# A change to a kernel

A Trainium2 kernel in raw Bass. Each change is traced through the code before it is run; then its result is given, and at the end why.

## The inputs

From the reference program:

~~~python
D_MODEL = 1024
BATCH = 1
SEQ = 1024
DEPTH = 1
HG_HEADS = 8
HG_KEY = 128
HG_VAL = D_MODEL // HG_HEADS
HG_FDIM = HG_HEADS * HG_KEY
HG_VDIM = HG_HEADS * HG_VAL
HG_CHUNK = 64
ATT_GROUPS = ((128, 1), (512, 4), (2048, 16))
N_GROUPS = 3
ATT_HEADS = 8
ATT_HEAD_DIM = 64
ATT_DIM = ATT_HEADS * ATT_HEAD_DIM
ROPE_THETA = 10000.0
N_BRANCH = 2
NORM_EPS = 1e-6
IN_SIZES = (HG_FDIM, HG_FDIM, HG_VDIM, HG_VDIM, 3 * N_GROUPS * ATT_DIM, ATT_DIM, N_BRANCH * D_MODEL)
IN_COLS = HG_FDIM * 2 + HG_VDIM * 2 + 3 * N_GROUPS * ATT_DIM + ATT_DIM + N_BRANCH * D_MODEL
IN_SPLITS = (HG_FDIM, 2 * HG_FDIM, 2 * HG_FDIM + HG_VDIM, 2 * HG_FDIM + 2 * HG_VDIM,
             2 * HG_FDIM + 2 * HG_VDIM + 3 * N_GROUPS * ATT_DIM,
             2 * HG_FDIM + 2 * HG_VDIM + 3 * N_GROUPS * ATT_DIM + ATT_DIM)
kernel_name = "hybrid_hgrn2_dilated_attn_gated_merge"
_drawn_inputs = setup_inputs
def setup_inputs(seed: int = 0) -> dict:
    key = jax.random.key(seed)
    ks = jax.random.split(key, 12)
    x = jax.random.normal(ks[0], (BATCH, SEQ, D_MODEL), jnp.float32)
    offsets = jax.random.randint(ks[1], (BATCH, 1), 0, 4096, dtype=jnp.int32)
    positions = offsets + jnp.arange(SEQ, dtype=jnp.int32)[None, :]
    norm_w = 1.0 + 0.02 * jax.random.normal(ks[2], (DEPTH, D_MODEL), jnp.float32)
    w_in = jax.random.normal(ks[3], (DEPTH, D_MODEL, IN_COLS), jnp.float32) * D_MODEL ** -0.5
    lb_logits = 0.5 * jax.random.normal(ks[4], (DEPTH + 1, HG_FDIM), jnp.float32)
    hgrn_norm_w = 1.0 + 0.02 * jax.random.normal(ks[5], (DEPTH, HG_VAL), jnp.float32)
    w_branch_a = jax.random.normal(ks[6], (DEPTH, HG_VDIM, D_MODEL), jnp.float32) * HG_VDIM ** -0.5
    w_branch_b = jax.random.normal(ks[7], (DEPTH, ATT_DIM, D_MODEL), jnp.float32) * ATT_DIM ** -0.5
    w_out = jax.random.normal(ks[8], (DEPTH, D_MODEL, D_MODEL), jnp.float32) * D_MODEL ** -0.5
    final_norm_w = 1.0 + 0.02 * jax.random.normal(ks[9], (D_MODEL,), jnp.float32)
    return {"x": x, "positions": positions, "norm_w": norm_w, "w_in": w_in, "lb_logits": lb_logits,
            "hgrn_norm_w": hgrn_norm_w, "w_branch_a": w_branch_a, "w_branch_b": w_branch_b,
            "w_out": w_out, "final_norm_w": final_norm_w}
def setup_inputs(seed=0):
    import zlib
    import numpy as np
    out = dict(_drawn_inputs(seed))
    spreads = {}
    factors = {'norm_w': 5.93, 'lb_logits': 3.166, 'hgrn_norm_w': 23.616, 'final_norm_w': 8.113}
    for name, (base, spread) in spreads.items():
        noise = np.random.default_rng([zlib.crc32(name.encode()), seed]).standard_normal(out[name].shape)
        drawn = base * np.exp(spread * noise) if base else spread * noise
        out[name] = __import__('jax').numpy.asarray(drawn.astype(out[name].dtype))
    for name, factor in factors.items():
        out[name] = (out[name] * factor).astype(out[name].dtype)
    return out
~~~

## The kernel

This version passes the check below. Parts that the changes do not touch are left out, as marked.

~~~python
import numpy as np
from contextlib import ExitStack
import concourse.bass as bass
from concourse import mybir
P = 128
D_MODEL = 1024
SEQ = 1024
KT = D_MODEL // P
HEADS = 8
NB = SEQ // P
HALF = SEQ // 2
GROUPS = 3
DILATIONS = (1, 4, 16)
PAIRS = 4
EDIM = 64
HG_CHUNKS = 6
AT_CHUNKS = 10
N_HG = HEADS * HG_CHUNKS
N_AT = PAIRS * AT_CHUNKS
N_IN = N_HG + N_AT
LEVELS = (64, 32, 16, 8, 4, 2)
EPS = 1e-6
NEG = -1e30
ROPE_THETA = 10000.0
TINY = 2.0 ** -64
def chunk_columns():
    hq, hf, hi, hg = (n * D_MODEL for n in range(4))
# ... lines 28 to 51 left out
    after = np.where(s >= i, 0.0, NEG)
# ... lines 53 to 67 left out
def build(nc, d, out):
# ... lines 69 to 74 left out
    with ctx:
        sem = lambda name: ctx.enter_context(nc.semaphore(name))
        top = [0]
        def place(name, shape, dt=f32):
            n = int(np.prod(shape[1:])) * {f32: 4, f32r: 4, i32: 4, bf16: 2, u8: 1}[dt]
            t = nc.alloc_sbuf_tensor_at(name, shape, dt, offset=top[0])
            top[0] += (n + 31) // 32 * 32
            assert top[0] <= nc.sbuf_usable_end // 32 * 32, (name, top[0])
            return t
        top[0] = (nc.sbuf_base + 31) // 32 * 32
        ident = place("ident", [P, P])
        col = place("col", [P, 4])
        norm_w = place("norm_w", [P, KT])
        w_stage = [place(f"w_stage{s}", [P, KT, P]) for s in range(2)]
        w_hi = [place(f"w_hi{s}", [P, KT, P], f32r) for s in range(2)]
        w_lo = [place(f"w_lo{s}", [P, KT, P], f32r) for s in range(2)]
# ... lines 91 to 100 left out
        h_hi = place("h_hi", [P, KT, SEQ], f32r)
        h_lo = place("h_lo", [P, KT, SEQ], f32r)
        phase_base = top[0]
        level_mask = place("level_mask", [P, 6, HALF], u8)
        reset = place("reset", [P, SEQ])
# ... lines 106 to 112 stand in the diff
        bb = place("bb", [P, SEQ])
        qq = place("qq", [P, SEQ])
        vt = place("vt", [P, SEQ])
        vv = place("vv", [P, NB, P])
# ... lines 117 to 119 left out
        q_lv = [place(f"q_lv{s}", [P, HALF]) for s in range(2)]
# ... lines 121 to 123 left out
        q_in = place("q_in", [P, SEQ])
        late_base = top[0]
        k_out = place("k_out", [P, SEQ])
        k_tok = place("k_tok", [P, NB, P])
# ... lines 128 to 135 stand in the diff
        x_sq = lf
        level_in, mask_t_in, sel_in = gg, vv, vv
        pos_in, turns, less = vt, o_sq, o_a
        top[0] = phase_base
        qk_hi = [[place(f"qk_hi{g}{s}", [P, SEQ], f32r) for s in range(2)] for g in range(GROUPS)]
# ... lines 141 to 146 left out
        pt = [place(f"pt{s}", [P, HALF]) for s in range(2)]
# ... lines 148 to 151 left out
        junk = place("junk", [P, 2, 2 * P])
        rejoin = top[0]
# ... lines 154 to 156 left out
        top[0] = rejoin
        m_rows = place("m_rows", [2, GROUPS, SEQ])
        oa_hi, oa_lo = h_hi, h_lo
        top[0] = phase_base
        ob_hi = place("ob_hi", [P, PAIRS, SEQ], f32r)
        ob_lo = place("ob_lo", [P, PAIRS, SEQ], f32r)
        mg_hi = place("mg_hi", [P, KT, SEQ], f32r)
        mg_lo = place("mg_lo", [P, KT, SEQ], f32r)
        wq_hi = place("wq_hi", [P, KT, 2 * P], f32r)
        wq_lo = place("wq_lo", [P, KT, 2 * P], f32r)
        part = place("part", [P, SEQ])
        o_stat = place("o_stat", [P, 3, NB])
        g_in = [cos_t, sin_t]
        br_in = [cos_t, sin_t, zz[0], zz[1]]
        top[0] = phase_base
        yy = place("yy", [P, NB, D_MODEL])
        fnw = part
        z_ps = [ctx.enter_context(nc.psum_tensor(f"z_ps{s}", [P, HALF], f32)) for s in range(2)]
        pa, pb, pc = (ctx.enter_context(nc.psum_tensor(n, [P, 2, HALF], f32)) for n in ("pa", "pb", "pc"))
# ... lines 176 to 179 left out
        const_in, lb_loaded, hg_loaded, pos_loaded, mask_loaded = (sem(n) for n in ("const_in", "lb_loaded", "hg_loaded", "pos_loaded", "mask_loaded"))
        x_loaded = [sem(f"x_loaded{t}") for t in range(NB)]
        ss_act, ss_dve, rms_done, rs_done, xn_done = (sem(n) for n in ("ss_act", "ss_dve", "rms_done", "rs_done", "xn_done"))
        xt_made, h_hi_done, h_lo_done = sem("xt_made"), sem("h_hi_done"), sem("h_lo_done")
        w_loaded = [sem(f"w_loaded{s}") for s in range(2)]
        w_hi_done, w_lo_done = sem("w_hi_done"), sem("w_lo_done")
        z_made = [sem(f"z_made{s}") for s in range(2)]
        z_taken = [sem(f"z_taken{s}") for s in range(2)]
        mask_done = sem("mask_done")
        lb_step, init_done = sem("lb_step"), sem("init_done")
        f_done, k_done, ln_done, b_done = sem("f_done"), sem("k_done"), sem("ln_done"), sem("b_done")
        eb_done, d_done, e_done = sem("eb_done"), sem("d_done"), sem("e_done")
        q_in_done, k_one_done, lv_done = sem("q_in_done"), sem("k_one_done"), sem("lv_done")
        k_out_done, kt_made, kt_taken = sem("k_out_done"), sem("kt_made"), sem("kt_taken")
        vt_made, v_taken, upd_made = sem("vt_made"), sem("v_taken"), sem("upd_made")
# ... lines 195 to 201 stand in the diff
        swapped, rope_a, rope_b, rope_sum = sem("swapped"), sem("rope_a"), sem("rope_b"), sem("rope_sum")
        qk_hi_done, qk_lo_done = sem("qk_hi_done"), sem("qk_lo_done")
        avt_made, av_taken = sem("avt_made"), sem("av_taken")
        mx_made, mx_taken, mt_made, mt_taken = sem("mx_made"), sem("mx_taken"), sem("mt_made"), sem("mt_taken")
        m_stored, m_loaded, mj_done, shift_done = sem("m_stored"), sem("m_loaded"), sem("mj_done"), sem("shift_done")
        st_made, pt_done, pu_made = sem("st_made"), sem("pt_done"), sem("pu_made")
        ob_taken = sem("ob_taken")
        den_ln, den_done, den_ag, ob_done, ob_stored = sem("den_ln"), sem("den_done"), sem("den_ag"), sem("ob_done"), sem("ob_stored")
        br_loaded = [sem(f"br_loaded{s}") for s in range(4)]
        br_hi_done, br_lo_done = sem("br_hi_done"), sem("br_lo_done")
        g_loaded = [sem(f"g_loaded{s}") for s in range(2)]
        ya_done, yb_done, mg_sum, mg_hi_done, mg_lo_done = sem("ya_done"), sem("yb_done"), sem("mg_sum"), sem("mg_hi_done"), sem("mg_lo_done")
        y_loaded = [sem(f"y_loaded{t}") for t in range(NB)]
        fnw_loaded = sem("fnw_loaded")
        qa_made, qa_taken, pb_made, pb_taken = sem("qa_made"), sem("qa_taken"), sem("pb_made"), sem("pb_taken")
        oss_done, orms_done, ors2_done, out_done = sem("oss_done"), sem("orms_done"), sem("ors2_done"), sem("out_done")
        out_stored = sem("out_stored")
        block = ctx.enter_context(nc.Block())
        ACT_SQUARES, DVE_SQUARES = (0, 2, 6, 7), (1, 3, 4, 5)
        first = lambda i: isinstance(i, int) and i == 0
        def value(eng, v):
            return v if isinstance(v, int) else eng.to_reg(v)
# ... lines 224 to 227 left out
        SUM_AFTER = [1, 3, 5, 7, 9, 11, 13, 15, 16, 17, 18, 19]
        SUM_SLOTS = {3: (0,), 4: (1,), 5: (2,), 6: (3,), 7: (4,), 8: (5,), 9: (6,), 10: (7, 8), 11: (9, 10), 12: (11,)}
        N_SUMS = len(SUM_AFTER)
        ROPE_STEPS = 22
        MASKS = 10
        N_BR = HEADS + PAIRS
        N_UNIT_HG = 2 + len(LEVELS)
# ... lines 235 to 240 stand in the diff
            if g == 1:
                return [(2 * m, 0, 2), (2 * m + 1, 256, 1)]
            return [(4 * m + c, P * c, 1) for c in range(4)]
# ... lines 244 to 250 left out
        def _(sp):
# ... lines 252 to 311 left out
            def attention(i, prev, cur):
                for c in range(AT_CHUNKS):
# ... lines 314 to 353 left out
                    if prev and cur and c == 8:
                        done = value(sp, 2 * i)
                        sp.wait_ge(const_in, 48)
                        sp.wait_ge(ob_done, done)
# ... lines 358 to 363 left out
            for t in range(N_BR - 1):
# ... lines 365 to 367 left out
                sp.dma_start(br_in[t % 4][:], src).then_inc(br_loaded[t % 4], 16)
            sp.wait_ge(br_lo_done, N_BR - 1)
            for j in range(KT):
# ... lines 371 to 377 stand in the diff
            for c in range(6):
                sp.wait_ge(w_lo_done, N_IN + 16 + c + 1)
                load_stage(N_IN + 16 + c + 2, c % 2)
                if c == 0:
# ... lines 382 to 388 stand in the diff
                sp.dma_start(out[P * t:P * (t + 1), :], yy[:, t, :]).then_inc(out_stored, 16)
            sp.wait_ge(out_stored, 16 * NB)
        @block.gpsimd
        def _(pool):
            for t in k_lv:
                nc.gpsimd.memset(t[:], 0.0).then_inc(init_done, 1)
            nc.gpsimd.memset(inv128[:], 1.0 / P).then_inc(init_done, 1)
            steps = [0]
            def link(ins):
                steps[0] += 1
                ins.then_inc(rope_step, 1)
                pool.wait_ge(rope_step, steps[0])
            pool.wait_ge(const_in, 48)
            pool.wait_ge(pos_loaded, 16)
            link(nc.gpsimd.tensor_copy(cos_t[:], pos_in[:].bitcast(i32)))
            link(nc.gpsimd.tensor_scalar(cos_t[:], cos_t[:], col[:, 0:1], None, ALU.mult))
# ... lines 405 to 408 left out
            pool.wait_ge(xt_made, 2 * KT)
# ... lines 410 to 434 left out
        def _(pe):
            def x_transpose(u):
# ... lines 437 to 439 left out
                for t in range(4):
                    last = nc.tensor.transpose((pa, pb)[u // 2 % 2][:, u % 2, P * t:P * (t + 1)],
# ... lines 442 to 444 left out
            for hf in range(2):
# ... lines 446 to 450 left out
                for k in range(KT):
# ... lines 452 to 454 left out
                    last = nc.tensor.matmul(z_ps[hf][:], w_lo[0][:, k, :], h_hi[:, k, t], start=False, stop=k == KT - 1)
# ... lines 456 to 458 left out
            def project(n, s, hf):
# ... lines 460 to 463 left out
                for k in range(KT):
                    nc.tensor.matmul(z_ps[hf][:], w_hi[s][:, k, :], h_hi[:, k, t], start=k == 0, stop=False)
                    nc.tensor.matmul(z_ps[hf][:], w_hi[s][:, k, :], h_lo[:, k, t], start=False, stop=False)
                    last = nc.tensor.matmul(z_ps[hf][:], w_lo[s][:, k, :], h_hi[:, k, t], start=False, stop=k == KT - 1)
                last.then_inc(z_made[hf], 1)
            def level_product(i, j):
# ... lines 470 to 478 left out
                for c in range(NB):
# ... lines 480 to 484 left out
                    if 2 <= j < 4:
                        span = LEVELS[j - 2]
                        for g in range(64 // span):
                            last = nc.tensor.matmul(dst[2 * span * g:2 * span * g + span, 64 * c + span * g:64 * c + span * (g + 1)],
# ... lines 489 to 491 left out
                    last = nc.tensor.matmul(dst[:, 64 * c:64 * c + 64], k_side, q_side, start=True, stop=True)
                last.then_inc(lvl_made, 1)
            def hgrn_cur(i, slot):
                if slot == 5:
# ... lines 496 to 498 left out
                    for c in range(NB):
                        last = nc.tensor.transpose(pa[:, c // 4, P * (c % 4):P * (c % 4 + 1)], k_out[:, P * c:P * c + P], ident[:])
# ... lines 501 to 505 left out
                if slot == 7:
# ... lines 507 to 509 left out
                    for c in range(NB):
                        last = nc.tensor.transpose(pa[:, c // 4, P * (c % 4):P * (c % 4 + 1)], vt[:, P * c:P * c + P], ident[:])
                    last.then_inc(vt_made, 1)
                if slot == 9:
                    pe.wait_ge(v_taken, i * 2 + 2)
                    if not isinstance(i, int) or i > 0:
                        pe.wait_ge(on_done, i)
                    for c in range(NB - 1):
                        last = nc.tensor.matmul(pc[:, c // 4, P * (c % 4):P * (c % 4 + 1)], k_tok[:, c, :], vv[:, c, :], start=True, stop=True)
                    last.then_inc(upd_made, 1)
            def hgrn_tail(i, slot):
                if slot == 1:
                    pe.wait_ge(lvl_taken, i * N_UNIT_HG)
                    pe.wait_ge(s_done, i * 7)
                    for c in range(NB):
                        o = pc[:, c // 4, P * (c % 4):P * (c % 4 + 1)]
                        last = nc.tensor.matmul(o, vv[:, c, :], scores[:, c, :], start=True, stop=c == 0)
                        if c:
# ... lines 528 to 536 stand in the diff
                for slot in range(2 * HG_CHUNKS):
                    if cur:
                        if not first(i) or slot >= 2:
                            project(i * HG_CHUNKS + slot // 2, slot // 2 % 2, slot % 2)
                        hgrn_cur(i, slot)
                    if prev:
                        hgrn_tail(i, slot)
            hgrn(0, False, True)
            with pe.Fori(1, HEADS) as i:
                hgrn(i, True, True)
# ... lines 547 to 553 stand in the diff
                pe.wait_ge(qk_hi_done, i * 6 + 2 * g + 2)
# ... lines 555 to 561 stand in the diff
                g, h, m = UNITS[u]
                rows = slice(EDIM * h, EDIM * (h + 1))
                base = (i - 1) * N_UNITS
                if u == 0:
# ... lines 566 to 575 left out
                mask = twice(mask_b[:, 3 * P:], 4) if g == 2 else mask_b[:, 0:cols] if cols == 3 * P else twice(mask_b[:, 0:2 * P], 2)
                nc.tensor.matmul(bank, ident_b[:], mask, start=True, stop=False)
# ... lines 578 to 580 left out
                for blk, at, n in units:
                    dst = pb[:, u % 2, at:at + P * n]
                    ks, qs = slice(P * blk, P * blk + P), slice(P * blk, P * (blk + n))
                    if g == 2:
                        last = nc.tensor.matmul(dst, qk_full[1][rows, ks], qk_full[0][rows, qs], start=False, stop=blk == units[-1][0])
# ... lines 586 to 592 left out
                    last = nc.tensor.matmul(dst, sel[:, h, :], row, start=False, stop=blk == units[-1][0])
                last.then_inc(st_made, 1)
            def weighted(i, u):
# ... lines 596 to 598 left out
                for blk, at, n in unit_keys(g, m):
                    for q in range(n):
# ... lines 601 to 603 left out
                        if opens:
                            k = (2 * g + h) * 2 + bank
                            if k >= 2:
                                pe.wait_ge(ob_taken, made + k - 1)
                        last = nc.tensor.matmul(pc[:, bank, P * ((blk + q) % 4):P * ((blk + q) % 4 + 1)], vb[:, g, blk, EDIM * h:EDIM * h + P],
                                                pt[u % 2][:, at + P * q:at + P * q + P], start=opens, stop=closes)
                last.then_inc(pu_made, 1)
            def attention(i, prev, cur):
                for slot in range(2 * AT_CHUNKS):
                    c = slot // 2
                    if cur:
                        project(N_HG + i * AT_CHUNKS + c, c % 2, slot % 2)
                    if first(i):
# ... lines 617 to 619 left out
                    if prev:
                        for u in UNIT_SLOTS.get(slot, ()):
                            scores_t(i, u)
                            if u:
                                weighted(i, u - 1)
                        if slot == 11:
# ... lines 626 to 640 stand in the diff
                        if prev:
                            pe.wait_ge(ob_taken, summed)
                        nc.tensor.transpose(pc[0:2 * GROUPS * NB, 0, 0:P], m_all[:], ident[:]).then_inc(mt_made, 1)
                    if cur and slot in (14, 16, 18):
# ... lines 645 to 649 left out
                        for b in range(NB):
                            last = nc.tensor.transpose(pb[:, b // 4, P * (b % 4):P * (b % 4 + 1)], v_t[:, P * b:P * b + P], ident[:])
                        last.then_inc(avt_made, 1)
            def branch(j, b, hf, ks=None):
                n = N_IN + 2 * j + b
                src_hi, src_lo = ((oa_hi, oa_lo), (ob_hi, ob_lo))[b]
                kt = (HEADS, PAIRS)[b]
                t = slice(HALF * hf, HALF * (hf + 1))
                dst = z_ps[hf][:] if b == 0 else pa[:, hf, :]
                for k in ks or range(kt):
                    if j == 0:
                        pe.wait_ge(br_lo_done, HEADS * b + k + 1)
                    if k == 0:
                        pe.wait_ge(w_lo_done, n + 1)
                        pe.wait_ge(z_taken[hf], n - b if j == 0 else n)
                    nc.tensor.matmul(dst, w_hi[b][:, k, :], src_hi[:, k, t], start=k == 0, stop=False)
                    nc.tensor.matmul(dst, w_hi[b][:, k, :], src_lo[:, k, t], start=False, stop=False)
                    last = nc.tensor.matmul(dst, w_lo[b][:, k, :], src_hi[:, k, t], start=False, stop=k == kt - 1)
                if k == kt - 1:
                    last.then_inc(z_made[hf], 1)
# ... lines 670 to 675 left out
            for hf in range(2):
                branch(0, 1, hf, (PAIRS - 1,))
            for j in range(1, KT):
                for b in range(2):
                    for hf in range(2):
                        branch(j, b, hf)
            def out_product(dst, t, w_h, w_l, cols, ks=range(KT)):
                tt = slice(P * t, P * t + P)
                for k in ks:
                    nc.tensor.matmul(dst, mg_hi[:, k, tt], w_h[:, k, cols], start=k == 0, stop=False)
                    nc.tensor.matmul(dst, mg_hi[:, k, tt], w_l[:, k, cols], start=False, stop=False)
                    last = nc.tensor.matmul(dst, mg_lo[:, k, tt], w_h[:, k, cols], start=False, stop=k == KT - 1)
# ... lines 688 to 704 stand in the diff
                if t == 2:
                    pe.wait_ge(qa_taken, NB)
# ... lines 707 to 712 stand in the diff
            act.wait_ge(const_in, 48)
            def square(t):
                act.wait_ge(x_loaded[t], 16)
                if t:
                    act.wait_ge(ss_act, ACT_SQUARES.index(t))
                nc.scalar.activation(x_sq[:], x_in[:, t, :], ACT.Square, accum_out=x_ss[:, t:t + 1]).then_inc(ss_act, 1)
            def normalise(hf):
                ts = slice(4 * hf, 4 * hf + 4)
                act.wait_ge(ss_act, 2 * hf + 2)
                act.wait_ge(ss_dve, 2 * hf + 2)
                nc.scalar.activation(x_rms[:, ts], x_ss[:, ts], ACT.Sqrt, scale=1.0 / D_MODEL, bias=col[:, 2:3]).then_inc(rms_done, 1)
                act.wait_ge(rs_done, hf + 1)
                for t in (4 * hf + 2, 4 * hf + 3):
                    nc.scalar.activation(x_in[:, t, :], x_in[:, t, :], ACT.Copy, scale=x_rs[:, t:t + 1]).then_inc(xn_done, 1)
            def take_x(u):
                k, hf = u % KT, u // KT
                act.wait_ge(xt_made, u + 1)
                nc.scalar.activation(h_hi[:, k, HALF * hf:HALF * (hf + 1)], (pa, pb)[u // 2 % 2][:, u % 2, :], ACT.Copy,
                                     scale=norm_w[:, k:k + 1]).then_inc(h_hi_done, 1)
            def split_hi(n, s):
                if not isinstance(n, int) or n >= 2:
                    act.wait_ge(z_made[1], n - 1)
                act.wait_ge(w_loaded[s], w_count(n, s))
                nc.scalar.activation(w_hi[s][:], w_stage[s][:], ACT.Copy).then_inc(w_hi_done, 1)
            def w_count(n, s):
                return 16 * (n // 2 + 1) if isinstance(n, int) else (n - s) * 8 + 16
            def take(n, hf, dst, func, **kw):
                act.wait_ge(z_made[hf], n + 1)
                nc.scalar.activation(dst[:, HALF * hf:HALF * (hf + 1)], z_ps[hf][:], func, **kw).then_inc(z_taken[hf], 1)
# ... lines 742 to 745 left out
            for u in range(KT):
                take_x(u)
                if u in (3, 7):
                    square(6 + u // 7)
# ... lines 750 to 757 stand in the diff
            def hgrn_cur(i, slot):
                if slot == 2:
                    act.wait_ge(f_done, i + 1)
                    nc.scalar.activation(lf[:], ff[:], ACT.Ln).then_inc(ln_done, 1)
                if slot == 3:
                    act.wait_ge(b_done, i + 1)
                    nc.scalar.activation(eb[:], bb[:], ACT.Exp).then_inc(eb_done, 1)
                if 4 <= slot <= 10:
                    level_exp(i, slot - 4)
                if slot == 6:
                    act.wait_ge(kt_made, i + 1)
                    for hf in range(2):
                        nc.scalar.activation(k_tok[:, 4 * hf:4 * hf + 4, :], pa[:, hf, :].rearrange("p (c k) -> p c k", k=P), ACT.Copy).then_inc(kt_taken, 1)
                if slot == 8:
                    act.wait_ge(vt_made, i + 1)
                    for hf in range(2):
                        nc.scalar.activation(vv[:, 4 * hf:4 * hf + 4, :], pa[:, hf, :].rearrange("p (c k) -> p c k", k=P), ACT.Copy).then_inc(v_taken, 1)
# ... lines 775 to 782 stand in the diff
                        nc.scalar.activation(o_rs[:, HALF * hf:HALF * (hf + 1)], pa[:, hf, :], ACT.Ln, bias=col[:, 2:3]).then_inc(ms_ln, 1)
                    act.wait_ge(ms_ln, i * 2)
                    nc.scalar.activation(o_rs[:], o_rs[:], ACT.Exp, scale=-0.5).then_inc(ors_done, 1)
            evacs = ((ff, ACT.Sigmoid), (qq, ACT.Silu), (vt, ACT.Copy), (gg, ACT.Silu), (gate[0], ACT.Sigmoid), (gate[1], ACT.Sigmoid))
            def hgrn(i, prev, cur):
                for slot in range(2 * HG_CHUNKS):
# ... lines 789 to 794 stand in the diff
                        hgrn_cur(i, slot)
                        if first(i) and slot == 4:
                            act.wait_ge(rope_step, 1)
                        if first(i) and slot == 6:
# ... lines 799 to 810 left out
            def attention(i, prev, cur):
                for slot in range(2 * AT_CHUNKS):
# ... lines 813 to 848 left out
                    if cur:
# ... lines 850 to 853 left out
                        elif c < 9:
# ... lines 855 to 861 left out
                            w = HALF // r
                            dst = v_t[:].rearrange("p (r i) -> p r i", r=r)[:, :, w * hf:w * (hf + 1)]
                            nc.scalar.activation(dst, z_ps[hf][:].rearrange("p (i r) -> p r i", r=r), ACT.Copy).then_inc(z_taken[hf], 1)
# ... lines 865 to 868 left out
                    if prev:
                        for u in UNIT_SLOTS.get(slot, ()):
# ... lines 871 to 874 left out
                            nc.scalar.activation(pt[u % 2][:, 0:cols], pb[:, u % 2, 0:cols], ACT.Exp).then_inc(pt_done, 1)
                    if not cur:
                        if 1 <= slot < N_BR:
# ... lines 878 to 884 stand in the diff
                        nc.scalar.activation(m_t[:], pc[0:2 * GROUPS * NB, 0, 0:P], ACT.Copy, scale=-1.0).then_inc(mt_taken, 1)
            def branch_hi(t):
                if t == 0:
                    act.wait_ge(z_made[1], N_IN)
                if t == HEADS:
                    act.wait_ge(st_made, (PAIRS - 1) * N_UNITS + 16)
                if t == N_BR - 1:
# ... lines 892 to 897 left out
                nc.scalar.activation(dst, src[:], ACT.Copy).then_inc(br_hi_done, 1)
# ... lines 899 to 908 left out
            branch_hi(N_BR - 1)
            def split_out_hi(n):
                c = n - N_IN - 16
                act.wait_ge(w_loaded[n % 2], w_count(n, n % 2))
                if c == 2:
                    act.wait_ge(z_made[1], N_IN + 16)
                dst = wq_hi if c < 2 else oa_hi
                nc.scalar.activation(dst[:, :, P * c:P * c + P], w_stage[n % 2][:], ACT.Copy).then_inc(w_hi_done, 1)
            for j in range(KT):
                for b in range(2):
                    n = N_IN + 2 * j + b + 1
                    if N_IN + 1 < n < N_IN + 16:
                        branch_w_hi(n)
                    elif n >= N_IN + 16:
# ... lines 923 to 930 stand in the diff
                act.wait_ge(pb_taken, 2 * t + 2)
                nc.scalar.activation(g_in[0][:], yy[:, t, :], ACT.Square, accum_out=o_stat[:, 0, t:t + 1]).then_inc(oss_done, 1)
                act.wait_ge(oss_done, t + 1)
                nc.scalar.activation(o_stat[:, 1, t:t + 1], o_stat[:, 0, t:t + 1], ACT.Sqrt, scale=1.0 / D_MODEL, bias=col[:, 2:3]).then_inc(orms_done, 1)
        @block.vector
        def _(dve):
            dve.wait_ge(lb_loaded, 16)
            nc.vector.tensor_tensor(lb[:, 0, :], lb_in[:, 0, :], lb_in[:, 1, :], ALU.max).then_inc(lb_step, 1)
            dve.wait_ge(lb_step, 1)
            for r in range(2):
                nc.vector.tensor_tensor(lb[:, 1 + r, :], lb_in[:, r, :], lb[:, 0, :], ALU.subtract).then_inc(lb_step, 1)
            dve.wait_ge(const_in, 48)
            def split_lo(n, s):
                dve.wait_ge(w_hi_done, n + 1)
                nc.vector.tensor_tensor(w_lo[s][:], w_stage[s][:], w_hi[s][:].bitcast(f32), ALU.subtract).then_inc(w_lo_done, 1)
            def square(t):
# ... lines 947 to 950 left out
                nc.vector.tensor_tensor_reduce(out=dd[1][:], in0=x_in[:, t, :], in1=x_in[:, t, :], scale=1.0, scalar=0.0,
                                               op0=ALU.mult, op1=ALU.add, accum_out=x_ss[:, t:t + 1]).then_inc(ss_dve, 1)
            square(1)
            square(3)
            for hf in range(2):
                ts = slice(4 * hf, 4 * hf + 4)
                dve.wait_ge(rms_done, hf + 1)
                nc.vector.reciprocal(x_rs[:, ts], x_rms[:, ts]).then_inc(rs_done, 1)
                dve.wait_ge(rs_done, hf + 1)
                for t in (4 * hf, 4 * hf + 1):
                    nc.vector.tensor_scalar(x_in[:, t, :], x_in[:, t, :], x_rs[:, t:t + 1], None, ALU.mult).then_inc(xn_done, 1)
                if hf == 0:
                    split_lo(0, 0)
                for u in range(KT * hf, KT * hf + KT):
                    k, ts = u % KT, slice(HALF * hf, HALF * (hf + 1))
                    dve.wait_ge(h_hi_done, u + 1)
                    nc.vector.scalar_tensor_tensor(h_lo[:, k, ts], (pa, pb)[u // 2 % 2][:, u % 2, :], norm_w[:, k:k + 1],
# ... lines 968 to 984 stand in the diff
                if u == 0:
                    b = bb[:].rearrange("p (c t) -> p c t", t=P)
                    nc.vector.tensor_tensor(dd[0][:].rearrange("p (c t) -> p c t", t=P), b[:, :, P - 1:P].to_broadcast([P, NB, P]), b, ALU.subtract).then_inc(d_done, 1)
                    return
                span = LEVELS[u - 1]
                n = HALF // span
# ... lines 991 to 993 left out
                nc.vector.tensor_tensor(dst[:, 0], b[:, :, 1, :], mid, ALU.subtract)
                nc.vector.tensor_tensor(dst[:, 1], mid, b[:, :, 0, :], ALU.subtract).then_inc(d_done, 1)
            def level_factors(i, u):
                dve.wait_ge(e_done, i * 7 + u + 1)
                if u == 0:
                    nc.vector.tensor_tensor(k_out[:], kk[:], ee[0][:], ALU.mult).then_inc(k_out_done, 1)
# ... lines 1000 to 1008 left out
            def pick(i, j):
# ... lines 1010 to 1015 left out
                if 2 <= j < 4:
                    for g in range(64 // span):
                        rows = slice(2 * span * g, 2 * span * g + span)
                        dst = scores[rows, :, 2 * span * g + span:2 * span * (g + 1)]
                        src = pb[rows, j % 2, :].rearrange("p (c t) -> p c t", t=64)[:, :, span * g:span * (g + 1)]
                        last = nc.vector.tensor_copy(dst, src)
# ... lines 1022 to 1025 left out
                mask = level_mask[:, j if j < 2 else j - 2, :].rearrange("p (n l) -> p n l", l=span)
                nc.vector.copy_predicated(dst, mask, src).then_inc(lvl_taken, 1)
            def hgrn_cur(i, slot):
# ... lines 1029 to 1059 left out
                elif slot >= 7:
                    pick(i, slot - 5)
                if slot == 10:
                    dve.wait_ge(upd_made, i + 1)
                    for c in range(1, NB):
                        src = pc[:, (c - 1) // 4, P * ((c - 1) % 4):P * ((c - 1) % 4 + 1)]
                        if c == 1:
                            nc.vector.tensor_copy(state[:, c, :], src).then_inc(s_done, 1)
                        else:
                            dve.wait_ge(s_done, i * 7 + c - 1)
                            nc.vector.scalar_tensor_tensor(state[:, c, :], state[:, c - 1, :], eb[:, P * c - 1:P * c], src, ALU.mult, ALU.add).then_inc(s_done, 1)
# ... lines 1071 to 1076 stand in the diff
                        dve.wait_ge(oa_stored, 16 * i - 16)
                    for hf in range(2):
                        t = slice(HALF * hf, HALF * (hf + 1))
                        last = nc.vector.tensor_tensor(o_a[:, t], pc[:, hf, :], o_rs[:, t], ALU.mult)
# ... lines 1081 to 1090 stand in the diff
                        hgrn_cur(i, slot)
            hgrn(0, False, True)
            dve.wait_ge(rope_step, ROPE_STEPS)
            with dve.Fori(1, HEADS) as i:
                hgrn(i, True, True)
            def row_max(i, g, m, h):
                u = 2 * (g * 4 + m) + h
                todo = max_queries(g, m)
                for k, (blk, at, before) in enumerate(todo):
                    lo, w = (at, 2 * P) if before else (at if g == 2 else at + P, P)
                    mask = mask_n[:, 2 * P:] if g == 2 else mask_n[:, 2 * P - w:2 * P]
                    at_m = (h * GROUPS + g) * NB + blk
                    done = max_count(u) + k
                    made, written = value(dve, i * 20 + u + 1), value(dve, i * N_MAX + done - 1)
                    dve.wait_ge(mask_done, MASKS)
                    if k == 0:
# ... lines 1107 to 1113 stand in the diff
                    c, hf = slot // 2, slot % 2
                    n = N_HG + i * AT_CHUNKS + c
                    if prev:
                        for k in SUM_SLOTS.get(slot, ()):
                            g, h, b = k // 4, k // 2 % 2, k % 2
                            dve.wait_ge(pu_made, (i - 1) * N_UNITS + SUM_AFTER[k] + 1)
                            if g == 0:
                                nc.vector.tensor_copy(acc[h][:, HALF * b:HALF * (b + 1)], pc[:, b, :]).then_inc(ob_taken, 1)
                            else:
                                r = DILATIONS[g]
                                dst = by_residue(acc[h][:], g)[:, r // 2 * b:r // 2 * (b + 1), :]
                                dve.wait_ge(ob_taken, (i - 1) * N_SUMS + k)
                                nc.vector.tensor_tensor(dst, pc[:, b, :].rearrange("p (r i) -> p r i", r=r // 2), dst, ALU.add).then_inc(ob_taken, 1)
                    if cur and hf == 0:
                        split_lo(n + 1, (c + 1) % 2)
                    if first(i):
# ... lines 1130 to 1170 left out
                    if prev and slot == 14:
# ... lines 1172 to 1176 left out
                        for h in range(2):
                            rows = slice(EDIM * h, EDIM * (h + 1))
                            nc.vector.tensor_tensor(o_b[rows, :], acc[h][rows, :], r_den[rows, :], ALU.mult).then_inc(ob_done, 1)
            def branch_lo(t):
                dve.wait_ge(br_hi_done, t + 1)
                lo, hi = (oa_lo[:, t, :], oa_hi[:, t, :]) if t < HEADS else (ob_lo[:, t - HEADS, :], ob_hi[:, t - HEADS, :])
# ... lines 1183 to 1193 left out
            branch_lo(N_BR - 1)
            dve.wait_ge(br_lo_done, N_BR)
            def split_out_lo(n):
                c = n - N_IN - 16
                dve.wait_ge(w_hi_done, n + 1)
                hi, lo = (wq_hi, wq_lo) if c < 2 else (oa_hi, oa_lo)
                cols = slice(P * c, P * c + P)
                nc.vector.tensor_tensor(lo[:, :, cols], w_stage[n % 2][:], hi[:, :, cols].bitcast(f32), ALU.subtract).then_inc(w_lo_done, 1)
            for j in range(KT):
                for b in range(2):
                    n = N_IN + 2 * j + b
                    if N_IN + 1 < n + 1 < N_IN + 16:
                        branch_w_lo(n + 1)
                    elif n + 1 >= N_IN + 16:
# ... lines 1208 to 1214 stand in the diff
                        if b == 0:
                            nc.vector.tensor_tensor(part[:, t], z_ps[hf][:], g_in[0][:, t], ALU.mult).then_inc(z_taken[hf], 1)
                        else:
                            nc.vector.tensor_tensor(g_in[1][:, t], pa[:, hf, :], g_in[1][:, t], ALU.mult).then_inc(z_taken[hf], 1)
# ... lines 1219 to 1228 stand in the diff
                nc.vector.tensor_tensor(yy[:, t, 0:2 * P], (z_ps[t % 4][:, 0:2 * P] if t % 4 < 2 else pb[:, t % 2, 0:2 * P]), yy[:, t, 0:2 * P], ALU.add).then_inc(qa_taken, 1)
                if t < 6:
                    split_out_lo(N_IN + 18 + t)
            dve.wait_ge(fnw_loaded, 16)
            for t in range(NB + 1):
                if t < NB:
                    src = (pc, pa, pb)[t % 3]
                    dve.wait_ge(pb_made, 2 * t + 1)
                    nc.vector.tensor_tensor(yy[:, t, 2 * P:6 * P], src[:, 0, :], yy[:, t, 2 * P:6 * P], ALU.add).then_inc(pb_taken, 1)
                    dve.wait_ge(pb_made, 2 * t + 2)
                    nc.vector.tensor_tensor(yy[:, t, 6 * P:], src[:, 1, 0:2 * P], yy[:, t, 6 * P:], ALU.add).then_inc(pb_taken, 1)
                if t:
                    dve.wait_ge(orms_done, t)
                    nc.vector.reciprocal(o_stat[:, 2, t - 1:t], o_stat[:, 1, t - 1:t]).then_inc(ors2_done, 1)
                    dve.wait_ge(ors2_done, t)
                    nc.vector.scalar_tensor_tensor(yy[:, t - 1, :], yy[:, t - 1, :], o_stat[:, 2, t - 1:t], fnw[:], ALU.mult, ALU.mult).then_inc(out_done, 1)
# ... lines 1245 to 1268 left out
~~~

## The check

Each version is built for the chip and then run in the instruction-level simulator with its race detector on. The run must end, and the outputs must be finite and agree with the reference within bounds. A version can fail by a data race, a semaphore race, a deadlock, NaN or inf, wrong values, a read of memory that it has not written, or a refusal by the build. The simulator fills memory that was never written with NaN and refuses most reads of bytes that still belong to an earlier tile.

## Change 1, to the kernel above

~~~diff
--- before.py
+++ after.py
@@ -106,7 +106,7 @@
         lb_in = place("lb_in", [P, 2, HEADS])
         lb = place("lb", [P, 6, HEADS])
         hgw = place("hgw", [P, 1])
-        inv128 = place("inv128", [P, P])
+        inv128 = place("inv128", [P, P], f32r)
         ff = place("ff", [P, SEQ])
         kk = place("kk", [P, SEQ])
         lf = place("lf", [P, SEQ])
@@ -128,8 +128,12 @@
         scores = place("scores", [P, NB, P])
         state = place("state", [P, NB, P])
         o_sq = place("o_sq", [P, SEQ])
+        sq_at = top[0]
         o_rs = place("o_rs", [P, SEQ])
         o_a = place("o_a", [P, SEQ])
+        top[0] = sq_at
+        sq_lo = place("sq_lo", [P, SEQ], f32r)
+        sq_hi = place("sq_hi", [P, SEQ], f32r)
         gate = [place(f"gate{s}", [P, SEQ]) for s in range(2)]
         top[0] = late_base
         x_in = place("x_in", [P, NB, D_MODEL])
@@ -195,7 +199,7 @@
         lvl_made, lvl_taken, s_done = sem("lvl_made"), sem("lvl_taken"), sem("s_done")
         pv_made, sq_done, ms_made, ms_ln = sem("pv_made"), sem("sq_done"), sem("ms_made"), sem("ms_ln")
         ors_done, on_done, oa_done = sem("ors_done"), sem("on_done"), sem("oa_done")
-        oa_stored = sem("oa_stored")
+        sq_lo_done, oa_stored = sem("sq_lo_done"), sem("oa_stored")
         gate_stored = [sem(f"gate_stored{s}") for s in range(2)]
         rope_step, sin_done = sem("rope_step"), sem("sin_done")
         vb_done = sem("vb_done")
@@ -235,6 +239,7 @@
         MAX_SLOTS = {8 + u: ((u // 4, u % 4),) for u in range(8)} | {16: ((2, 0), (2, 1))}
         N_MAX = 2 * GROUPS * NB
         max_count = lambda u: 2 * u if u <= 16 else 32 + 4 * (u - 16)
+        max_bank = lambda g, m: pc if (g, m) == (2, 1) else pa
         def unit_keys(g, m):
             if g == 0:
                 return [(c, 256 * (c - 2 * m), 2 if c < NB - 1 else 1) for c in (2 * m, 2 * m + 1)]
@@ -371,7 +376,7 @@
                 n = N_IN + 2 * j
                 for c in range(2):
                     if j:
-                        sp.wait_ge(mg_sum, j)
+                        sp.wait_ge(mg_sum, 2 * j)
                     sp.dma_start(g_in[c][:], gate_d[c, j]).then_inc(g_loaded[c], 16)
                     sp.wait_ge(w_lo_done, n + c + 1)
                     load_stage(n + c + 2, c)
@@ -382,7 +387,7 @@
                     sp.wait_ge(z_made[1], N_IN + 16)
                     for t in range(NB):
                         sp.dma_start(yy[:, t, :], d["x"][P * t:P * (t + 1), :]).then_inc(y_loaded[t], 16)
-                    sp.wait_ge(mg_lo_done, KT)
+                    sp.wait_ge(mg_lo_done, 2 * KT)
                     sp.dma_start(fnw[:], d["final_norm_w"].to_broadcast([P, D_MODEL])).then_inc(fnw_loaded, 16)
             for t in range(NB):
                 sp.wait_ge(out_done, t + 1)
@@ -528,9 +533,11 @@
                             last = nc.tensor.matmul(o, state[:, c, :], q_in[:, P * c:P * c + P], start=False, stop=True)
                     last.then_inc(pv_made, 1)
                 if slot == 3:
-                    pe.wait_ge(sq_done, i * 2)
+                    pe.wait_ge(sq_lo_done, i)
                     for hf in range(2):
-                        last = nc.tensor.matmul(pa[:, hf, :], inv128[:], o_sq[:, HALF * hf:HALF * (hf + 1)], start=True, stop=True)
+                        t = slice(HALF * hf, HALF * (hf + 1))
+                        nc.tensor.matmul(pa[:, hf, :], inv128[:], sq_hi[:, t], start=True, stop=False)
+                        last = nc.tensor.matmul(pa[:, hf, :], inv128[:], sq_lo[:, t], start=False, stop=True)
                     last.then_inc(ms_made, 1)
             pe.wait_ge(init_done, 3)
             def hgrn(i, prev, cur):
@@ -547,7 +554,10 @@
             def maxima(i, g, m, h):
                 u = 2 * (g * 4 + m) + h
                 rows = slice(EDIM * h, EDIM * (h + 1))
-                if u >= 2:
+                if max_bank(g, m) is pc:
+                    if not first(i):
+                        pe.wait_ge(ob_taken, i * N_SUMS)
+                elif u >= 2:
                     pe.wait_ge(mx_taken, i * N_MAX + max_count(u - 1))
                 elif not first(i):
                     pe.wait_ge(mx_taken, i * N_MAX)
@@ -555,7 +565,7 @@
                 for blk, at, before in max_queries(g, m):
                     lo = blk - 1 if before else blk
                     at += 0 if before or g == 2 else P
-                    last = nc.tensor.matmul(pa[:, h, at:at + P * (blk + 1 - lo)], qk_hi[g][0][rows, P * blk:P * blk + P],
+                    last = nc.tensor.matmul(max_bank(g, m)[:, h, at:at + P * (blk + 1 - lo)], qk_hi[g][0][rows, P * blk:P * blk + P],
                                             qk_hi[g][1][rows, P * lo:P * blk + P], start=True, stop=True)
                 last.then_inc(mx_made, 1)
             def scores_t(i, u):
@@ -626,15 +636,17 @@
                             weighted(i, N_UNITS - 1)
                     if not cur:
                         for hf in range(2):
-                            if 3 <= slot < 3 + HEADS:
+                            if 3 <= slot < 9:
                                 branch(0, 0, hf, (slot - 3,))
-                            elif 3 + HEADS <= slot < 2 + N_BR:
-                                branch(0, 1, hf, (slot - 3 - HEADS,))
+                            elif slot == 12:
+                                branch(0, 0, hf, (6, 7))
+                            elif slot == 13:
+                                branch(0, 1, hf, (0, 1, 2))
                     if cur:
                         for g, m in MAX_SLOTS.get(slot, ()):
                             for h in range(2):
                                 maxima(i, g, m, h)
-                    if cur and slot == 18:
+                    if cur and slot == 17:
                         maxed, summed = value(pe, i * N_MAX + N_MAX), value(pe, i * N_SUMS)
                         pe.wait_ge(const_in, 48)
                         pe.wait_ge(mx_taken, maxed)
@@ -688,17 +700,19 @@
                 return last
             quarter = slice(0, 2 * P)
             pe.wait_ge(w_lo_done, N_IN + 18)
-            pe.wait_ge(mg_lo_done, KT - 1)
+            pe.wait_ge(mg_lo_done, 2 * KT - 2)
             qa_bank = (z_ps[0][:, quarter], z_ps[1][:, quarter], pb[:, 0, quarter], pb[:, 1, quarter])
             for t in range(2):
                 pe.wait_ge(z_taken[t], N_IN + 16)
                 out_product(qa_bank[t], t, wq_hi, wq_lo, quarter, range(KT - 1))
-            pe.wait_ge(mg_lo_done, KT)
+            pe.wait_ge(mg_lo_done, 2 * KT - 1)
             for t in range(NB):
+                if t == 4:
+                    pe.wait_ge(mg_lo_done, 2 * KT)
                 if t >= 4:
                     pe.wait_ge(qa_taken, t - 3)
                 out_product(qa_bank[t % 4], t, wq_hi, wq_lo, quarter, range(KT - 1 if t < 2 else 0, KT)).then_inc(qa_made, 1)
-            pe.wait_ge(w_lo_done, N_IN + 24)
+            pe.wait_ge(w_lo_done, N_IN + 22)
             pe.wait_ge(ob_taken, N_SUMS * PAIRS)
             for t in range(NB):
                 dst = (pc, pa, pb)[t % 3]
@@ -707,6 +721,8 @@
                 if t >= 3:
                     pe.wait_ge(pb_taken, 2 * t - 4)
                 out_product(dst[:, 0, :], t, oa_hi, oa_lo, slice(2 * P, 6 * P)).then_inc(pb_made, 1)
+                if t == 0:
+                    pe.wait_ge(w_lo_done, N_IN + 24)
                 out_product(dst[:, 1, 0:2 * P], t, oa_hi, oa_lo, slice(6 * P, 8 * P)).then_inc(pb_made, 1)
         @block.scalar
         def _(act):
@@ -750,8 +766,6 @@
             normalise(1)
             for u in range(KT, 2 * KT):
                 take_x(u)
-            act.wait_ge(lb_step, 3)
-            nc.scalar.activation(lb[:, 1:3, :], lb[:, 1:3, :], ACT.Exp).then_inc(lb_step, 1)
             def level_exp(i, u):
                 act.wait_ge(d_done, i * 7 + u + 1)
                 nc.scalar.activation(ee[u % 2][:], dd[u % 2][:], ACT.Exp).then_inc(e_done, 1)
@@ -775,8 +789,12 @@
             def hgrn_tail(i, slot):
                 if slot == 2:
                     act.wait_ge(pv_made, i)
+                    if not isinstance(i, int) or i > 1:
+                        act.wait_ge(oa_stored, 16 * i - 16)
                     for hf in range(2):
-                        nc.scalar.activation(o_sq[:, HALF * hf:HALF * (hf + 1)], pc[:, hf, :], ACT.Square).then_inc(sq_done, 1)
+                        t = slice(HALF * hf, HALF * (hf + 1))
+                        nc.scalar.activation(sq_hi[:, t], pc[:, hf, :], ACT.Square)
+                        nc.scalar.activation(o_sq[:, t], pc[:, hf, :], ACT.Square).then_inc(sq_done, 1)
                 if slot == 4:
                     act.wait_ge(ms_made, i)
                     for hf in range(2):
@@ -789,6 +807,9 @@
                     c, hf = slot // 2, slot % 2
                     if cur and hf == 0:
                         split_hi(i * HG_CHUNKS + c + 1, (c + 1) % 2)
+                    if first(i) and slot == 0:
+                        act.wait_ge(lb_step, 3)
+                        nc.scalar.activation(lb[:, 1:3, :], lb[:, 1:3, :], ACT.Exp).then_inc(lb_step, 1)
                     if prev:
                         hgrn_tail(i, slot)
                     if cur:
@@ -878,7 +899,7 @@
                             branch_hi(slot - 1)
                         if slot == 12:
                             branch_w_hi(N_IN + 1)
-                    if cur and slot == 18:
+                    if cur and slot == 17:
                         act.wait_ge(mt_made, i + 1)
                         if prev:
                             act.wait_ge(m_stored, 16 * i)
@@ -923,8 +944,10 @@
                         split_out_hi(n)
                 if j == KT - 1:
                     split_out_hi(N_IN + 17)
-                act.wait_ge(mg_sum, j + 1)
-                nc.scalar.activation(mg_hi[:, j, :], part[:], ACT.Copy).then_inc(mg_hi_done, 1)
+                for hf in range(2):
+                    t = slice(HALF * hf, HALF * (hf + 1))
+                    act.wait_ge(mg_sum, 2 * j + hf + 1)
+                    nc.scalar.activation(mg_hi[:, j, t], part[:, t], ACT.Copy).then_inc(mg_hi_done, 1)
             for c in range(2, 8):
                 split_out_hi(N_IN + 16 + c)
             for t in range(NB):
@@ -968,17 +991,6 @@
                                                    h_hi[:, k, ts].bitcast(f32), ALU.mult, ALU.subtract).then_inc(h_lo_done, 1)
                     if u in (3, 7):
                         square(4 + u // 7)
-            dve.wait_ge(lb_step, 4)
-            nc.vector.tensor_tensor(lb[:, 3, :], lb[:, 1, :], lb[:, 2, :], ALU.add).then_inc(lb_step, 1)
-            dve.wait_ge(lb_step, 5)
-            nc.vector.reciprocal(lb[:, 3, :], lb[:, 3, :]).then_inc(lb_step, 1)
-            dve.wait_ge(lb_step, 6)
-            nc.vector.tensor_tensor(lb[:, 4, :], lb[:, 1, :], lb[:, 3, :], ALU.mult).then_inc(lb_step, 1)
-            dve.wait_ge(lb_step, 7)
-            nc.vector.tensor_scalar(lb[:, 5, :], lb[:, 4, :], -1.0, 1.0, ALU.mult, ALU.add).then_inc(lb_step, 1)
-            dve.wait_ge(lb_step, 8)
-            nc.vector.tensor_scalar(lb[:, 4, :], lb[:, 4, :], TINY, None, ALU.max).then_inc(lb_step, 1)
-            dve.wait_ge(lb_step, 9)
             dve.wait_ge(hg_loaded, 32)
             dve.wait_ge(init_done, 3)
             def exponents(i, u):
@@ -1071,6 +1083,9 @@
             def hgrn_tail(i, slot):
                 if slot == 0:
                     pick(i - 1, N_UNIT_HG - 1)
+                if slot == 3:
+                    dve.wait_ge(sq_done, 2 * i)
+                    nc.vector.tensor_tensor(sq_lo[:], o_sq[:], sq_hi[:].bitcast(f32), ALU.subtract).then_inc(sq_lo_done, 1)
                 if slot == 5:
                     dve.wait_ge(ors_done, i)
                     if not isinstance(i, int) or i > 1:
@@ -1081,10 +1096,24 @@
                     last.then_inc(on_done, 1)
                     dve.wait_ge(on_done, i)
                     nc.vector.scalar_tensor_tensor(o_a[:], o_a[:], hgw[:], gg[:], ALU.mult, ALU.mult).then_inc(oa_done, 1)
+            def lower_bound():
+                dve.wait_ge(lb_step, 4)
+                nc.vector.tensor_tensor(lb[:, 3, :], lb[:, 1, :], lb[:, 2, :], ALU.add).then_inc(lb_step, 1)
+                dve.wait_ge(lb_step, 5)
+                nc.vector.reciprocal(lb[:, 3, :], lb[:, 3, :]).then_inc(lb_step, 1)
+                dve.wait_ge(lb_step, 6)
+                nc.vector.tensor_tensor(lb[:, 4, :], lb[:, 1, :], lb[:, 3, :], ALU.mult).then_inc(lb_step, 1)
+                dve.wait_ge(lb_step, 7)
+                nc.vector.tensor_scalar(lb[:, 5, :], lb[:, 4, :], -1.0, 1.0, ALU.mult, ALU.add).then_inc(lb_step, 1)
+                dve.wait_ge(lb_step, 8)
+                nc.vector.tensor_scalar(lb[:, 4, :], lb[:, 4, :], TINY, None, ALU.max).then_inc(lb_step, 1)
+                dve.wait_ge(lb_step, 9)
             def hgrn(i, prev, cur):
                 for slot in range(2 * HG_CHUNKS):
                     if cur and slot % 2 == 0:
                         split_lo(i * HG_CHUNKS + slot // 2 + 1, (slot // 2 + 1) % 2)
+                    if first(i) and slot == 0:
+                        lower_bound()
                     if prev:
                         hgrn_tail(i, slot)
                     if cur:
@@ -1107,7 +1136,7 @@
                         dve.wait_ge(mx_made, made)
                     if not first(i) or done >= 2:
                         dve.wait_ge(mx_taken, written)
-                    nc.vector.tensor_tensor_reduce(out=junk[:, done % 2, 0:w], in0=pa[:, h, lo:lo + w], in1=mask, scale=1.0, scalar=NEG,
+                    nc.vector.tensor_tensor_reduce(out=junk[:, done % 2, 0:w], in0=max_bank(g, m)[:, h, lo:lo + w], in1=mask, scale=1.0, scalar=NEG,
                                                        op0=ALU.add, op1=ALU.max, accum_out=m_all[:, at_m:at_m + 1]).then_inc(mx_taken, 1)
             def attention(i, prev, cur):
                 for slot in range(2 * AT_CHUNKS):
@@ -1208,7 +1237,7 @@
                         split_out_lo(n + 1)
                     dve.wait_ge(g_loaded[b], 16 * (j + 1))
                     if b == 0 and j:
-                        dve.wait_ge(mg_lo_done, j)
+                        dve.wait_ge(mg_lo_done, 2 * j)
                     for hf in range(2):
                         t = slice(HALF * hf, HALF * (hf + 1))
                         dve.wait_ge(z_made[hf], n + 1)
@@ -1219,10 +1248,13 @@
                 if j == KT - 1:
                     split_out_lo(N_IN + 17)
                 for hf in range(2):
+                    t = slice(HALF * hf, HALF * (hf + 1))
                     dve.wait_ge(z_taken[hf], N_IN + 2 * j + 2)
-                nc.vector.tensor_tensor(part[:], part[:], g_in[1][:], ALU.add).then_inc(mg_sum, 1)
-                dve.wait_ge(mg_hi_done, j + 1)
-                nc.vector.tensor_tensor(mg_lo[:, j, :], part[:], mg_hi[:, j, :].bitcast(f32), ALU.subtract).then_inc(mg_lo_done, 1)
+                    nc.vector.tensor_tensor(part[:, t], part[:, t], g_in[1][:, t], ALU.add).then_inc(mg_sum, 1)
+                for hf in range(2):
+                    t = slice(HALF * hf, HALF * (hf + 1))
+                    dve.wait_ge(mg_hi_done, 2 * j + hf + 1)
+                    nc.vector.tensor_tensor(mg_lo[:, j, t], part[:, t], mg_hi[:, j, t].bitcast(f32), ALU.subtract).then_inc(mg_lo_done, 1)
             for t in range(NB):
                 dve.wait_ge(qa_made, t + 1)
                 dve.wait_ge(y_loaded[t], 16)
~~~

### Trace

1. The diff, in order.
- `inv128` becomes f32r. `sq_lo` lands on `o_rs` bytes and `sq_hi` on `o_a` bytes. `sq_lo_done` is new.
- `max_bank` sends maxima (2,1) to `pc`.
- SP waits on `mg_sum` and `mg_lo_done` double.
- The PE mean-square becomes two matmuls per half. The branch slots are regrouped and the maxima transpose moves from slot 18 to 17.
- The output product waits for halves of `mg_lo`, then for N_IN+22, then for N_IN+24.
- ACT: the `lb` Exp moves into `hgrn(0)` slot 0, slot 2 writes `sq_hi`, and `mg_hi` is made in halves.
- DVE: the `lb` chain moves into `lower_bound()`, slot 3 makes `sq_lo`, and the sum and `mg_lo` go in halves.

2. Layout. `top[0] = sq_at`, then two [P, SEQ] 4-byte tiles, gives 8192 bytes, the same as `o_rs` plus `o_a`. `gate` keeps its address and the total does not grow.

3. Does `sq_hi` overwrite an `o_a` still being stored? ACT in tail i waits `oa_stored >= 16*i-16`. For i=2 that is 16, the one store of tail 1; for i=8 it is 112, seven stores. For i=1 the earlier user is the rope scratch `less = o_a`. ACT waits `pv_made` 1, PE before it waits `lvl_taken` 8, and the eighth comes from `pick(0, 7)` in DVE's tail slot 0, after `dve.wait_ge(rope_step, ROPE_STEPS)`. That orders it. The SP line that stores `o_a` is left out; DVE already needed the same count at slot 5 of the same trip.

4. Does `sq_lo` meet live `o_rs`? DVE writes it at tail slot 3; the last reader is DVE's own multiply at the previous slot 5. ACT writes `o_rs` at slot 4 after `ms_made` i, when PE has read both halves. DVE writes `o_a` after `ors_done`, behind that ACT wait. Each reuse is covered.

5. Reads of the new tiles. DVE waits `sq_done >= 2*i`: two increments per tail. The Square into `sq_hi` carries no increment but precedes the counted one, and the PSUM page of the Trainium skill calls the ScalarE queue strict FIFO. PE waits `sq_lo_done >= i`, one per tail. `o_sq` is next rewritten after ACT has seen `ms_made`, which follows the DVE read. The pair starts with `start=True` and ends with `stop=True` in one bank, so the sum is hi plus lo over 128.

6. Could slot 3 deadlock? DVE slot 3 needs ACT slot 2, which needs PE slot 1, which needs DVE slot 0 and the state updates of the earlier trip. PE slot 3 needs DVE slot 3, and ACT slot 4 needs PE slot 3. The chain always points to an earlier or equal slot with its own prerequisites behind it. No cycle appears.

7. Operand legality. Both matmul operands are f32r. `sq_hi` is written by ACT and `sq_lo` by DVE in f32r, as `w_hi` and `w_lo` are. `inv128` is now filled by `nc.gpsimd.memset(inv128[:], 1.0 / P)` on an f32r tile. 1/128 is a power of two, so no rounding is lost. Whether a memset may name f32r as its output is something the Trainium skill does not say, and no printed line settles it. This remains a build risk.

8. Lower bound. DVE's early steps reach `lb_step` 3, ACT at `hgrn(0)` slot 0 makes 4, and DVE carries it to 9 before `hgrn_cur(0, 0)`. ACT runs `split_hi(1, 1)` first, which has no z wait for n=1; DVE's `split_lo(1, 1)` needs only that. The increments stay sequential. The removed waits return whole in the function.

9. Maxima in `pc`. For (2,1), u is 18 and 19, in banks `pc[:,0]` and `pc[:,1]`. With i=1 PE waits `ob_taken` 12, all sums of pair 0, whose last SUM_SLOTS entry is slot 12. With i=0 there is no such wait: is DVE's `o_a` read of `pc` finished? PE has just waited `mx_taken` 32 for u=17, and those increments follow DVE's tail slot 5 in its FIFO queue. ACT's Square reads precede `sq_done`, which DVE awaited. DVE reads `max_bank(g, m)` after `mx_made` i*20+19 or 20. The transpose into `pc` waits `mx_taken` i*48+48, so it cannot overtake those reads.

10. Slot 17. PE needs all 48 maxima; the last products are issued at slot 16. ACT's block follows its evacuation of slot 17, and `m_stored` 16*i covers `m_t`. DVE's maxima placement is in lines left out; the printed counts need nothing issued by PE after slot 17.

11. Branches. Slots 3 to 8 give k 0 to 5, slot 12 gives 6 and 7, slot 13 gives k 0,1,2 of branch b; the later call adds k=3. Every k occurs once and `z_made` rises at k=7 and k=3. ACT's splits for k=6 and 7 are made at slots 7 and 8, its `branch_w_hi(N_IN + 1)` at slot 12, no later than needed. `pa` was released by the `mx_taken` wait of the last maxima.

12. Merge halves. Each j adds two to `mg_sum`, `mg_hi_done` and `mg_lo_done`. At j=0 ACT waits 1 and 2, at j=7 it waits 15 and 16. SP waits 2j before reloading `g_in`; DVE waits 2j before overwriting `part`; `fnw`, which is `part`, waits 16. The DVE sum waits `z_taken` N_IN+2j+2, covering its own products in that half.

13. Output product. k 0 to 6 need 14 = 2*KT-2. Count 15 makes half 0 of k=7, tokens 0 to 511, t 0 to 3; t=4 waits 16. `w_lo_done` N_IN+22 means c up to 5, columns below 768, exactly `slice(2P, 6P)`. N_IN+24 precedes columns 768 to 1023. ACT and DVE writes of later columns touch other bytes, and DVE issues all six splits within its quarter loop without needing the later products.

14. Forecast. No race, wrong count or cycle follows from the printed lines. The riskiest new access is `sq_hi` over `o_a`, closed by `act.wait_ge(oa_stored, 16 * i - 16)`. The remaining doubt is the f32r memset of `inv128`, which would show as a build refusal. A pass is the likelier result.

Verdict before the run: it passes the check (chance of passing: 73 in 100).

### Result

The version was refused by the build.

~~~text
AssertionError: memset: ap has dtype dt.float32r, which MEMSET cannot write (the compiler back end fails NEFF generation with NCC_IXCG864, an ISA check); memset a float32 bitcast of the access pattern instead, ap.bitcast(dt.float32), which fills it with the constant's float32 bits (a float32r matmul truncates the low 12 mantissa bits of whatever the tile holds)
  line 1298, in kernel: build(nc, d, out)
  line 396, in build: @block.gpsimd
  line 400, in _: nc.gpsimd.memset(inv128[:], 1.0 / P).then_inc(init_done, 1)
~~~

## Trying a fix

Step 7 of the trace named this doubt. `place("inv128", [P, P], f32r)` makes the output of `nc.gpsimd.memset(inv128[:], 1.0 / P)` dt.float32r, which MEMSET cannot write. The repair fills the same bytes through a float32 view and keeps the f32r tile for the matmuls.

~~~diff
--- before.py
+++ after.py
@@ -398,5 +398,5 @@
             for t in k_lv:
                 nc.gpsimd.memset(t[:], 0.0).then_inc(init_done, 1)
-            nc.gpsimd.memset(inv128[:], 1.0 / P).then_inc(init_done, 1)
+            nc.gpsimd.memset(inv128[:].bitcast(f32), 1.0 / P).then_inc(init_done, 1)
             steps = [0]
             def link(ins):
~~~

The memset now names float32, and 1/128 is a power of two, so its low 12 mantissa bits are zero and the f32r matmul reads it exactly. Both types are four bytes, so no address or count moves, and `init_done` still reaches 3. The refusal came before any simulation, so a race on the shared `o_rs` and `o_a` bytes or on `pc` could still show. The printed waits appear to close those, which makes a pass likely. Chance of passing: 83 in 100.

The patched version passed the check.

The run confirms that the float32 view clears the refusal and that the rest of the change passes the check. The patch cures the fault, adds no order and gives up no part of the change. The patched version was not run on a chip. That `init_done` reaches 3 rests partly on the number of `k_lv` tiles, which lines left out set, though `pe.wait_ge(init_done, 3)` was satisfied. No other printed place needs mending.

## Why change 1 failed

The rule that decides the case is one of opcode and output type, and it comes from the message alone: a fill may not write a float32r access pattern, whatever its constant. Before the change the default type of `place` made the tile f32, and the same line was legal. The builder asserts at that call, before any semaphore matters.

On a chip. The build refuses this version, so no program exists and nothing reaches a chip.

The trace in hindsight. Step 7 named the cause but left it open, and step 14 then forecast a pass at 73. The comparison with `w_hi` and `w_lo` in step 7 supported only the activation and `tensor_tensor` outputs, and it said nothing of a fill. The printed code showed the gap: the other visible fill, `nc.gpsimd.memset(t[:], 0.0)`, writes the `k_lv` tiles, whose dtype is in lines left out. Every other f32r writer that is printed is an ACT activation or a DVE arithmetic instruction. The retyped tile was the one with a new pairing of opcode and dtype.

Step 11 also names the wrong wait: `pa` is freed by `pe.wait_ge(mx_taken, maxed)` before the transpose of `m_all`, which counts all 48 maxima. The wait in front of the last maxima in `pa`, u=17, is satisfied by count 32 of the pair and does not cover the reads of u=16 and 17.

To carry over. When a change retypes a tile to float32r, list each instruction that writes it and check that this opcode may write that dtype. A MEMSET may not, whatever activations and `tensor_tensor` do on other tiles, and an exact constant does not help.
